# A change to a kernel

A Trainium2 kernel in Tile. Each change is traced through the code before it is run; then its result is given, and at the end why.

## The inputs

From the reference program:

~~~python
D_MODEL = 2048
BATCH = 1
SEQ = 256
DEPTH = 1
MIX_WIDTH = D_MODEL // 2
N_BRANCHES = 3
EPS = 1e-6
CHUNK = 128
GM_WIDTH = MIX_WIDTH
GM_GROUP_CH = 128
GM_GROUPS = GM_WIDTH // GM_GROUP_CH
S5_WIDTH = MIX_WIDTH
S5_GROUP_CH = 16
S5_GROUPS = S5_WIDTH // S5_GROUP_CH
S5_STATE = 64
DT_MIN = 1e-3
DT_MAX = 1e-1
SB_WIDTH = MIX_WIDTH
SB_HEAD_DIM = 128
SB_HEADS = SB_WIDTH // SB_HEAD_DIM
SB_BLOCK = 128
PROJ_COLS = 2 * GM_WIDTH + S5_WIDTH + 3 * SB_WIDTH + N_BRANCHES * D_MODEL
D_FF = 4 * D_MODEL
kernel_name = "hybrid_gated_gmlp_s5_stickbreak"
~~~

The reference program's inputs, by name, type and shape:

~~~text
x: float32 [1, 256, 2048]
norm1_g: float32 [1, 2048]
w_in: float32 [1, 2048, 12288]
b_gate: float32 [1, 3, 2048]
gm_norm_g: float32 [1, 1024]
gm_w_s: float32 [1, 8, 128, 128]
gm_b_s: float32 [1, 8, 128]
s5_lambda_re: float32 [1, 64, 64]
s5_lambda_im: float32 [1, 64, 64]
s5_log_dt: float32 [1, 64]
s5_b_re: float32 [1, 64, 64, 16]
s5_b_im: float32 [1, 64, 64, 16]
s5_c_re: float32 [1, 64, 16, 64]
s5_c_im: float32 [1, 64, 16, 64]
s5_d: float32 [1, 1024]
s5_w_glu: float32 [1, 1024, 1024]
s5_b_glu: float32 [1, 1024]
w_branch: float32 [1, 3, 1024, 2048]
w_out: float32 [1, 2048, 2048]
norm2_g: float32 [1, 2048]
w_mlp_in: float32 [1, 2048, 8192]
w_mlp_out: float32 [1, 8192, 2048]
final_g: float32 [2048]
~~~

## The kernel

This version passes the check below.

~~~python
import math
from contextlib import ExitStack
import numpy as np
import concourse.bass as bass
import concourse.tile as tile
from concourse import mybir
from concourse._compat import with_exitstack
F32 = mybir.dt.float32
F32R = mybir.dt.float32r
I32 = mybir.dt.int32
AF = mybir.ActivationFunctionType
ALU = mybir.AluOpType
AX = mybir.AxisListType
P = 128
D = 2048
T = 256
NT = T // P
KT = D // P
MIX = 1024
MT = MIX // P
FF = 8192
NPAIR = 32
EPS = 1e-6
NACT = 32
NRAW = 4
MANUAL = [getattr(mybir.EngineType, n) for n in ("PE", "DVE", "Activation", "SP")]
UNIT_NS = 2560.0
MAGIC = 12582912.0
C_G1, C_G2, C_BG, C_GM, C_D, C_GLU = 0, 16, 32, 80, 88, 96
NCOLS = 104
class Split:
    def __init__(self, ctx, nkt, name):
        self.ctx, self.name = ctx, name
        self.t = [None] * (nkt // 2)
    def pair(self, i):
        if self.t[i] is None:
            self.t[i] = self.ctx.a4([P, 2, 2, T], F32R, f"{self.name}{i}")
        return self.t[i]
    def hi(self, kt):
        return self.pair(kt // 2)[:, kt % 2, 0, :]
    def lo(self, kt):
        return self.pair(kt // 2)[:, kt % 2, 1, :]
class Ctx:
    pass
class Metered:
    def __init__(self, eng):
        self.eng, self.spent = eng, 0.0
    def __getattr__(self, name):
        fn = getattr(self.eng, name)
        def call(*a, **kw):
            o = kw.get("out", a[0] if a else None)
            n = 1
            for d in o.shape[1:]:
                n *= d
            if name == "tensor_reduce":
                n = 16
            fast = name in ("tensor_scalar", "memset", "tensor_copy")
            self.spent += 65 + n * (0.52 if fast else 1.042)
            return fn(*a, **kw)
        return call
@with_exitstack
def hybrid_trunk(
    ctx: ExitStack,
    tc: tile.TileContext,
    x: bass.AP,
    w_in: bass.AP,
    w_br: bass.AP,
    w_out: bass.AP,
    w_glu: bass.AP,
    w_m1: bass.AP,
    w_m2: bass.AP,
    cols: bass.AP,
    final_g: bass.AP,
    gm_ws: bass.AP,
    gm_bs: bass.AP,
    s5_par: bass.AP,
    s5_b: bass.AP,
    s5_c: bass.AP,
    out: bass.AP,
):
    nc = tc.nc
    V, S, G, PE = Metered(nc.vector), nc.scalar, nc.gpsimd, nc.tensor
    ctx.enter_context(tc.manual_schedule(engines=set(MANUAL)))
    const = ctx.enter_context(tc.tile_pool(name="const", bufs=1))
    acts = ctx.enter_context(tc.tile_pool(name="acts", bufs=NACT))
    wraw = ctx.enter_context(tc.tile_pool(name="wraw", bufs=NRAW))
    whi = ctx.enter_context(tc.tile_pool(name="whi", bufs=4))
    wlo = ctx.enter_context(tc.tile_pool(name="wlo", bufs=4))
    s5w = ctx.enter_context(tc.tile_pool(name="s5w", bufs=2))
    dram = ctx.enter_context(tc.tile_pool(name="dram", bufs=1, space=bass.MemoryType.DRAM))
    ps_mm = ctx.enter_context(tc.tile_pool(name="ps_mm", bufs=4, space=bass.MemoryType.PSUM))
    ps_sd = ctx.enter_context(tc.tile_pool(name="ps_sd", bufs=4, space=bass.MemoryType.PSUM))
    env = Ctx()
    def a4(shape, dt, name):
        return acts.tile(shape, dt, tag="a4", name=name)
    env.a4 = a4
    def cst(shape, name, dt=F32):
        return const.tile(shape, dt, tag=name, name=name)
    def t2k(shape, name):
        return s5w.tile(shape, F32, tag="t2k", name=name)
    def side(name):
        return ps_sd.tile([P, 512], F32, tag="sd", name=name)
    units = []
    def add_units(src, g, k0, k1):
        r = []
        for ku in range(k0, k1):
            r.append(len(units))
            units.append(src[g, ku])
        return r
    plan = []
    for kind, grps in (("s5", (4, 5)), ("q", (6, 7)), ("k", (8, 9)), ("v", (10, 11)),
                       ("vg", (2, 3)), ("u", (0, 1))):
        for i, g in enumerate(grps):
            plan.append((kind, i, add_units(w_in, g, 0, 8)))
    for d in range(4):
        for n in (2, 0):
            plan.append((f"gate{n}", d, add_units(w_in, 12 + 4 * n + d, 0, 8)))
            plan.append((f"br{n}", d, add_units(w_br[n], d, 0, 4)))
    for d in range(4):
        plan.append(("gate1", d, add_units(w_in, 12 + 4 + d, 0, 8)))
    for i in range(2):
        plan.append(("glu", i, add_units(w_glu, i, 0, 4)))
    for d in range(4):
        plan.append(("br1", d, add_units(w_br[1], d, 0, 4)))
    for i in range(4):
        plan.append(("out", i, add_units(w_out, i, 0, 8)))
    for q in range(4):
        for i in range(4):
            plan.append(("m1", (q, i), add_units(w_m1, 4 * q + i, 0, 8)))
        for i in range(4):
            plan.append(("m2", (q, i), add_units(w_m2, i, 8 * q, 8 * q + 8)))
    raws, loaded = [], {}
    def dma_to(n):
        while len(raws) <= min(n, len(units) - 1):
            u = len(raws)
            raw = wraw.tile([P, 2, 512], F32, tag="raw", name=f"raw{u}")
            nc.sync.dma_start(raw, units[u])
            raws.append(raw)
    nconv = [0]
    def conv_to(n, parts=1):
        while nconv[0] <= min(n, len(units) - 1):
            u = nconv[0]
            dma_to(u)
            raw = raws[u]
            raws[u] = None
            if u >= len(units) - 4:
                hi, lo = (a4([P, 2, 512], F32R, f"{n_}{u}") for n_ in ("hi", "lo"))
            else:
                hi = whi.tile([P, 2, 512], F32R, tag="hi", name=f"hi{u}")
                lo = wlo.tile([P, 2, 512], F32R, tag="lo", name=f"lo{u}")
            w = 2 // parts
            for j in range(parts):
                k = slice(j * w, j * w + w)
                S.copy(hi[:, k, :], raw[:, k, :])
                V.tensor_sub(lo[:, k, :], raw[:, k, :], hi[:, k, :].bitcast(F32))
            loaded[u] = (hi, lo)
            nconv[0] += 1
    BAR = "bar"
    tasks = []
    credit = [0.0]
    def pump():
        credit[0] = min(credit[0] + UNIT_NS - V.spent, 2 * UNIT_NS)
        V.spent = 0.0
        for ent in list(tasks):
            while credit[0] > V.spent:
                try:
                    c = next(ent[1])
                except StopIteration:
                    tasks.remove(ent)
                    break
                if c == BAR:
                    break
    def drain(name):
        for ent in list(tasks):
            if ent[0] == name:
                for _ in ent[1]:
                    pass
                tasks.remove(ent)
    def spawn(name, gen, front=True):
        tasks.insert(0 if front else len(tasks), (name, gen))
    slot = [0]
    late = []
    def flush():
        while late and late[0][0] <= slot[0]:
            late.pop(0)[1]()
    def begin_unit(u, lead):
        dma_to(u + 5)
        conv_to(u + lead)
        flush()
        return loaded.pop(u)
    def end_unit():
        pump()
        slot[0] += 1
    def run_T(us, src, evac, lead=3, mid=None, delay=1):
        ps = [ps_mm.tile([P, 2, T], F32, tag="mm", name=f"mm{us[0]}_{b}") for b in range(2)]
        nk = len(us)
        for i, u in enumerate(us):
            hi, lo = begin_unit(u, lead)
            for nb in range(4):
                po = ps[nb // 2][:, nb % 2, :]
                for k in range(2):
                    kt = 2 * i + k
                    wh, wl = (t[:, k, nb * P:(nb + 1) * P] for t in (hi, lo))
                    PE.matmul(po, lhsT=wh, rhs=src.hi(kt), start=kt == 0 and nb % 2 == 0, stop=False)
                    PE.matmul(po, lhsT=wh, rhs=src.lo(kt), start=False, stop=False)
                    PE.matmul(po, lhsT=wl, rhs=src.hi(kt), start=False,
                              stop=kt == 2 * nk - 1 and nb % 2 == 1)
                if nb == 1 and mid is not None:
                    mid(i)
            if i == nk - 1:
                for b in range(2):
                    late.append((slot[0] + delay, lambda b=b: evac(b, ps[b])))
            end_unit()
    def run_N(us, src, evac):
        ps = [ps_mm.tile([P, 512], F32, tag="mm", name=f"mm{us[0]}_{tt}") for tt in range(NT)]
        nk = len(us)
        for i, u in enumerate(us):
            hi, lo = begin_unit(u, 3)
            for tt in range(NT):
                for k in range(2):
                    kt = 2 * i + k
                    xh = src.hi(kt)[:, tt * P:(tt + 1) * P]
                    xl = src.lo(kt)[:, tt * P:(tt + 1) * P]
                    PE.matmul(ps[tt], lhsT=xh, rhs=hi[:, k, :], start=kt == 0, stop=False)
                    PE.matmul(ps[tt], lhsT=xh, rhs=lo[:, k, :], start=False, stop=False)
                    PE.matmul(ps[tt], lhsT=xl, rhs=hi[:, k, :], start=False, stop=kt == 2 * nk - 1)
            if i == nk - 1:
                for tt in range(NT):
                    late.append((slot[0] + 1, lambda tt=tt: evac(tt, ps[tt])))
            end_unit()
    def run_last(us, src, evac):
        w = []
        nk = len(us)
        for tt, c0, c1 in ((0, 0, 512), (1, 0, 256), (1, 256, 512)):
            ps = ps_mm.tile([P, 512], F32, tag="mm", name=f"mml{tt}_{c0}")
            po = ps[:, 0:c1 - c0]
            for kt in range(2 * nk):
                if kt % 2 == 0 and tt == 0:
                    w.append(begin_unit(us[kt // 2], 3))
                    slot[0] += 1
                hi, lo = (t[:, kt % 2, c0:c1] for t in w[kt // 2])
                xh = src.hi(kt)[:, tt * P:(tt + 1) * P]
                xl = src.lo(kt)[:, tt * P:(tt + 1) * P]
                PE.matmul(po, lhsT=xh, rhs=hi, start=kt == 0, stop=False)
                PE.matmul(po, lhsT=xh, rhs=lo, start=False, stop=False)
                PE.matmul(po, lhsT=xl, rhs=hi, start=False, stop=kt == 2 * nk - 1)
            evac(tt, c0, c1, po)
    def inv_rms(ss, n, name):
        w = ss.shape[1]
        s = cst([P, w], name + "_s")
        V.tensor_reduce(out=s, in_=ss, axis=AX.X, op=ALU.add)
        V.tensor_scalar(out=s, in0=s, scalar1=1.0 / n, scalar2=EPS, op0=ALU.mult, op1=ALU.add)
        r = cst([P, w], name + "_r")
        G.tensor_tensor(r, s, mhalf[:, 0:w], ALU.pow)
        return r
    def sumsq(src, acc, junk):
        S.activation(junk, src, AF.Square, accum_out=acc)
    def split1(dst, kt, src):
        S.copy(dst.hi(kt), src)
        V.tensor_sub(dst.lo(kt), src, dst.hi(kt).bitcast(F32))
    def split2(dst, i, src):
        t = dst.pair(i)
        S.copy(t[:, :, 0, :], src)
        V.tensor_sub(t[:, :, 1, :], src, t[:, :, 0, :].bitcast(F32))
    def transposes(chunk, half, name):
        pt = side(name)
        for j in range(2):
            for tt in range(NT):
                PE.transpose(pt[:, j * T + tt * P:j * T + (tt + 1) * P],
                             chunk[:, tt, (2 * half + j) * P:(2 * half + j + 1) * P], ident)
        return pt
    def split_scaled(pt, dst, kt0, gcol):
        for j in range(2):
            kt = kt0 + j
            sc = colv[:, gcol + kt:gcol + kt + 1]
            S.activation(dst.hi(kt), pt[:, j * T:(j + 1) * T], AF.Copy, scale=sc)
            V.scalar_tensor_tensor(out=dst.lo(kt), in0=pt[:, j * T:(j + 1) * T], scalar=sc,
                                   in1=dst.hi(kt).bitcast(F32), op0=ALU.mult, op1=ALU.subtract)
    xt = [a4([P, NT, 512], F32, f"x{c}") for c in range(4)]
    def load_x(c, lo=0, hi=512):
        nc.sync.dma_start(xt[c][:, :, lo:hi],
                          x[:, c * 512 + lo:c * 512 + hi].rearrange("(a p) c -> p a c", p=P))
    load_x(0, 0, 256)
    dma_to(0)
    load_x(0, 256, 512)
    dma_to(1)
    load_x(1)
    dma_to(2)
    load_x(2)
    dma_to(3)
    load_x(3)
    colv = cst([P, NCOLS], "colv")
    S.dma_start(colv, cols)
    par = cst([P, 3, NPAIR], "par")
    S.dma_start(par, s5_par)
    ones = cst([P, P], "ones")
    G.memset(ones, 1.0)
    ident = cst([P, P], "ident")
    G.affine_select(out=ident, in_=ones, pattern=[[1, P]], compare_op=ALU.is_equal,
                    fill=0.0, base=0, channel_multiplier=-1)
    nones = cst([P, P], "nones")
    G.memset(nones, -1.0)
    ntri = cst([P, P], "ntri")
    G.affine_select(out=ntri, in_=nones, pattern=[[-1, P]], compare_op=ALU.is_gt,
                    fill=0.0, base=0, channel_multiplier=1)
    mhalf = cst([P, NT], "mhalf")
    V.memset(mhalf, -0.5)
    xs = Split(env, KT, "xs")
    ss1 = cst([P, NT, 4], "ss1")
    ssv = cst([P, NT, 2], "ssv")
    ss2 = cst([P, NT, 4], "ss2")
    ss3 = cst([P, NT, 5], "ss3")
    V.memset(ss3, 0.0)
    rbc = cst([P, T], "rbc")
    r1 = []
    def x_half(i):
        c, half = divmod(i, 2)
        pt = transposes(xt[c], half, f"xt{i}")
        split_scaled(pt, xs, 2 * i, C_G1)
    def x_mid(i):
        for j in {0: (1,), 1: (2, 3), 3: (4, 5), 5: (6, 7)}.get(i, ()):
            x_half(j)
    def norm1_sums():
        for c in range(4):
            for tt in range(NT):
                sumsq(xt[c][:, tt, :], ss1[:, tt, c:c + 1], xt[c][:, tt, :])
            yield BAR
        yield from norm1_rows()
    def norm1_rows():
        yield BAR
        r1.append(inv_rms(ss1, D, "r1"))
        diag = [t2k([P, P], f"diag{tt}") for tt in range(NT)]
        for tt in range(NT):
            V.tensor_scalar(out=diag[tt], in0=ident, scalar1=r1[0][:, tt:tt + 1], scalar2=None, op0=ALU.mult)
        yield 600
        pr = side("prow")
        for tt in range(NT):
            PE.matmul(pr[:, tt * P:(tt + 1) * P], lhsT=ones, rhs=diag[tt], start=True, stop=True)
        yield BAR
        S.copy(rbc, pr[:, :T])
    s5x = [a4([P, 4, T], F32, f"s5x{i}") for i in range(2)]
    gs = Split(env, MT, "gs")
    ud = dram.tile([P, MT, 2, T], F32R, name="ud")
    bd = dram.tile([P, MT, 2, 2 * P], F32R, name="bd")
    st = {}
    def s5_split_b():
        for i in range(2):
            br = a4([P, 4, 2 * P], F32, f"br{i}")
            S.dma_start(br, s5_b[:, 4 * i:4 * i + 4])
            yield BAR
            yield BAR
            hi = a4([P, 4, 2 * P], F32R, f"bh{i}")
            lo = a4([P, 4, 2 * P], F32R, f"bl{i}")
            S.copy(hi, br)
            V.tensor_sub(lo, br, hi.bitcast(F32))
            yield 1135
            yield BAR
            G.dma_start(bd[:, 4 * i:4 * i + 4, 0, :], hi)
            G.dma_start(bd[:, 4 * i:4 * i + 4, 1, :], lo)
    def s5_split_u(i):
        hi = a4([P, 4, T], F32R, f"uh{i}")
        lo = a4([P, 4, T], F32R, f"ul{i}")
        S.copy(hi, s5x[i])
        V.tensor_sub(lo, s5x[i], hi.bitcast(F32))
        yield 1135
        yield BAR
        G.dma_start(ud[:, 4 * i:4 * i + 4, 0, :], hi)
        G.dma_start(ud[:, 4 * i:4 * i + 4, 1, :], lo)
    def dve_exp(dst, src, name):
        sh = list(src.shape)
        def tmp(n, dt=F32):
            return s5w.tile(sh, dt, tag="e" + n, name=f"{name}_{n}", bufs=1)
        xc, n, r, p, n1 = tmp("x"), tmp("n"), tmp("r"), tmp("p"), tmp("m")
        V.tensor_scalar(out=xc, in0=src, scalar1=-104.0, scalar2=89.0, op0=ALU.max, op1=ALU.min)
        V.tensor_scalar(out=n, in0=xc, scalar1=1.4426950408889634, scalar2=MAGIC, op0=ALU.mult, op1=ALU.add)
        V.tensor_scalar(out=n, in0=n, scalar1=-MAGIC, scalar2=None, op0=ALU.add)
        V.scalar_tensor_tensor(out=r, in0=n, scalar=-0.693359375, in1=xc, op0=ALU.mult, op1=ALU.add)
        V.scalar_tensor_tensor(out=r, in0=n, scalar=2.12194440e-4, in1=r, op0=ALU.mult, op1=ALU.add)
        yield 500
        V.tensor_scalar(out=p, in0=r, scalar1=1.0 / 5040, scalar2=None, op0=ALU.mult)
        for f in (720, 120, 24, 6, 2, 1):
            V.scalar_tensor_tensor(out=p, in0=p, scalar=1.0 / f, in1=r, op0=ALU.add, op1=ALU.mult)
        V.tensor_scalar(out=p, in0=p, scalar1=1.0, scalar2=None, op0=ALU.add)
        yield 800
        V.tensor_scalar(out=n1, in0=n, scalar1=0.5, scalar2=MAGIC, op0=ALU.mult, op1=ALU.add)
        V.tensor_scalar(out=n1, in0=n1, scalar1=-MAGIC, scalar2=None, op0=ALU.add)
        V.tensor_sub(n, n, n1)
        for i, m in enumerate((n1, n)):
            e = tmp(f"i{i}", I32)
            V.tensor_scalar(out=e, in0=m, scalar1=8388608.0, scalar2=127.0 * 8388608.0,
                            op0=ALU.mult, op1=ALU.add)
            V.tensor_mul(p if i == 0 else dst, p, e.bitcast(F32))
        yield 700
    def s5_prep():
        lre, lim, ldt = par[:, 0, :], par[:, 1, :], par[:, 2, :]
        sh = [P, NPAIR]
        def tl(n):
            return cst(sh, "s5_" + n)
        dt, mag, a, b = tl("dt"), tl("mag"), tl("a"), tl("b")
        yield from dve_exp(dt, ldt, "edt")
        V.tensor_mul(a, lre, dt)
        yield from dve_exp(mag, a, "emag")
        V.tensor_mul(a, lim, dt)
        V.tensor_scalar(out=b, in0=a, scalar1=0.15915494309189535, scalar2=MAGIC, op0=ALU.mult, op1=ALU.add)
        V.tensor_scalar(out=b, in0=b, scalar1=-MAGIC, scalar2=None, op0=ALU.add)
        for c in (-6.28125, -0.0019350051879882812, -3.019916050561733e-07):
            V.scalar_tensor_tensor(out=a, in0=b, scalar=c, in1=a, op0=ALU.mult, op1=ALU.add)
        V.tensor_scalar(out=a, in0=a, scalar1=-3.1415925, scalar2=3.1415925, op0=ALU.max, op1=ALU.min)
        cs = cst([P, 2, NPAIR], "s5_cs")
        sh_ = tl("shalf")
        yield 700
        yield BAR
        S.activation(cs[:, 1, :], a, AF.Sin)
        S.activation(sh_, a, AF.Sin, scale=0.5)
        yield BAR
        V.tensor_mul(sh_, sh_, sh_)
        V.tensor_scalar(out=cs[:, 0, :], in0=sh_, scalar1=-2.0, scalar2=1.0, op0=ALU.mult, op1=ALU.add)
        nre, nim, den = tl("nre"), tl("nim"), tl("den")
        V.tensor_mul(nre, mag, cs[:, 0, :])
        V.tensor_scalar(out=nre, in0=nre, scalar1=-1.0, scalar2=None, op0=ALU.add)
        V.tensor_mul(nim, mag, cs[:, 1, :])
        V.tensor_mul(den, lre, lre)
        V.tensor_mul(a, lim, lim)
        V.tensor_add(den, den, a)
        V.reciprocal(den, den)
        yield 1000
        kre, kim = tl("kre"), tl("kim")
        V.tensor_mul(kre, nre, lre)
        V.tensor_mul(a, nim, lim)
        V.tensor_add(kre, kre, a)
        V.tensor_mul(kre, kre, den)
        V.tensor_mul(kim, nim, lre)
        V.tensor_mul(a, nre, lim)
        V.tensor_sub(kim, kim, a)
        V.tensor_mul(kim, kim, den)
        yield 800
        e1 = a4([P, 2, NPAIR, 16], F32, "e1")
        e16 = a4([P, 2, NPAIR, 8], F32, "e16")
        t1 = s5w.tile([P, 2, NPAIR, 8], F32, tag="T1", name="et1", bufs=1)
        t2 = s5w.tile([P, 2, NPAIR, 8], F32, tag="T2", name="et2", bufs=1)
        def unit_len():
            V.tensor_mul(t1[:, :, :, 0], cs, cs)
            V.tensor_add(a, t1[:, 0, :, 0], t1[:, 1, :, 0])
            V.tensor_scalar(out=a, in0=a, scalar1=-0.5, scalar2=1.5, op0=ALU.mult, op1=ALU.add)
            V.tensor_mul(cs, cs, a[:, None, :].to_broadcast([P, 2, NPAIR]))
        unit_len()
        for e, ms in ((e1, (1, 2, 4, 8)), (e16, (1, 2, 4))):
            V.memset(e[:, 0, :, 0:1], 1.0)
            V.memset(e[:, 1, :, 0:1], 0.0)
            for m in ms:
                bc = [P, 2, NPAIR, m]
                v1, v2, e0 = t1[:, :, :, 0:m], t2[:, :, :, 0:m], e[:, :, :, 0:m]
                V.tensor_mul(v1, e0, cs[:, 0:1, :, None].to_broadcast(bc))
                V.tensor_mul(v2, e0, cs[:, 1:2, :, None].to_broadcast(bc))
                V.tensor_sub(e[:, 0, :, m:2 * m], v1[:, 0], v2[:, 1])
                V.tensor_add(e[:, 1, :, m:2 * m], v1[:, 1], v2[:, 0])
                yield 300 + 100 * m
                b2 = [P, 2, NPAIR]
                u1, u2 = t1[:, :, :, 0], t2[:, :, :, 0]
                V.tensor_mul(u1, cs, cs[:, 0:1, :].to_broadcast(b2))
                V.tensor_mul(u2, cs, cs[:, 1:2, :].to_broadcast(b2))
                V.tensor_sub(cs[:, 0, :], u1[:, 0], u2[:, 1])
                V.tensor_add(cs[:, 1, :], u1[:, 1], u2[:, 0])
                unit_len()
                yield 900
        st.update(mag=mag, kre=kre, kim=kim, e1=e1, e16=e16, e128=cs)
    def s5_run():
        mag, kre, kim, e1, e16, e128 = (st[n] for n in ("mag", "kre", "kim", "e1", "e16", "e128"))
        bu_of, cks, cts, st_of, bs_of, tab, py, pbs, tmp = {}, {}, {}, {}, {}, {}, {}, {}, {}
        bdv = bd.rearrange("(i p) h s c -> p h s i c", p=32)
        udv = ud.rearrange("(i p) h s c -> p h s i c", p=32)
        def stack(ch):
            h, c = divmod(ch, 2)
            bs = s5w.tile([P, 2, 2 * P], F32R, tag="bs", name=f"bs{ch}")
            su = s5w.tile([P, 2, T], F32R, tag="su", name=f"su{ch}")
            for blk in range(3):
                rows = slice(32 * blk, 32 * blk + 32)
                G.dma_start(bs[rows], bdv[:, h, blk % 2, 2 * c:2 * c + 2])
                G.dma_start(su[rows], udv[:, h, blk // 2, 2 * c:2 * c + 2])
            bs_of[ch], st_of[ch] = bs, su
            if c == 1:
                ct = s5w.tile([P, 2, 4, 32], F32, tag="ct", name=f"ct{h}", bufs=1)
                S.dma_start(ct, s5_c[:, h])
                cts[h] = ct
        def bu_mm(ch):
            su, bs = st_of.pop(ch), bs_of.pop(ch)
            pbs[ch] = []
            for j in range(2):
                pb = side(f"pb{ch}_{j}")
                for ri in range(2):
                    PE.matmul(pb[:, ri * T:(ri + 1) * T], lhsT=bs[0:96, j, ri * P:(ri + 1) * P],
                              rhs=su[0:96, j, :], start=True, stop=True)
                pbs[ch].append(pb)
        def bu_evac(ch):
            bu = a4([P, 2, 2, T], F32, f"bu{ch}")
            for j, pb in enumerate(pbs.pop(ch)):
                S.copy(bu[:, :, j, :], pb.rearrange("p (r t) -> p r t", r=2))
            bu_of[ch] = bu
        def make_ck(h):
            ct = cts.pop(h)
            ck = s5w.tile([P, 2, 4, 32], F32, tag="ck", name=f"ck{h}")
            u1 = s5w.tile([P, 2, 4, 32], F32, tag="T1", name=f"cu1_{h}", bufs=1)
            u2 = s5w.tile([P, 2, 4, 32], F32, tag="T2", name=f"cu2_{h}", bufs=1)
            js = slice(4 * h, 4 * h + 4)
            bc = [P, 2, 4, 32]
            V.tensor_mul(u1, ct, kre[:, None, js, None].to_broadcast(bc))
            V.tensor_mul(u2, ct, kim[:, None, js, None].to_broadcast(bc))
            V.tensor_sub(ck[:, 0], u1[:, 0], u2[:, 1])
            f = "p j c -> p (j c)"
            V.scalar_tensor_tensor(out=ck[:, 1].rearrange(f), in0=u1[:, 1].rearrange(f), scalar=-1.0,
                                   in1=u2[:, 0].rearrange(f), op0=ALU.mult, op1=ALU.subtract)
            cks[h] = ck
        def table_a(ch):
            j0 = 2 * ch
            cs = tab[ch] = a4([P, 2, 2, T], F32, f"cs{ch}")
            t1 = s5w.tile([P, 2, 2, P], F32, tag="T1", name=f"tt1_{ch}", bufs=1)
            t2 = s5w.tile([P, 2, 2, P], F32, tag="T2", name=f"tt2_{ch}", bufs=1)
            bc = [P, 2, 8, 16]
            def hi_(ri):
                return e16[:, ri, j0:j0 + 2, :, None].to_broadcast(bc)
            def lo_(ri):
                return e1[:, ri, j0:j0 + 2, None, :].to_broadcast(bc)
            def v4(t, ri):
                return t[:, ri].rearrange("p j (a b) -> p j a b", a=8)
            for ri in range(2):
                V.tensor_mul(v4(t1, ri), hi_(0), lo_(ri))
                V.tensor_mul(v4(t2, ri), hi_(1), lo_(ri))
                yield 670
            V.tensor_sub(cs[:, 0, :, 0:P], t1[:, 0], t2[:, 1])
            V.tensor_add(cs[:, 1, :, 0:P], t1[:, 1], t2[:, 0])
            yield 670
        def table_b(ch):
            cs = tab[ch]
            m = tmp[ch] = t2k([P, 2, 2, P], f"td{ch}")
            for j in range(2):
                jj = 2 * ch + j
                for ri in range(2):
                    S.activation(m[:, ri, j, :], cs[:, 1, j, 0:P], AF.Copy, scale=e128[:, 1 - ri, jj:jj + 1])
        def table_c(ch):
            cs, m = tab[ch], tmp.pop(ch)
            for j in range(2):
                jj = 2 * ch + j
                for ri in range(2):
                    V.scalar_tensor_tensor(out=cs[:, ri, j, P:T], in0=cs[:, 0, j, 0:P],
                                           scalar=e128[:, ri, jj:jj + 1], in1=m[:, ri, j, :],
                                           op0=ALU.mult, op1=ALU.add if ri else ALU.subtract)
                yield 400
        def rotate(cs, z, sign):
            t1 = s5w.tile([P, 2, 2, T], F32, tag="T1", name="rt1", bufs=1)
            t2 = s5w.tile([P, 2, 2, T], F32, tag="T2", name="rt2", bufs=1)
            f1 = "p r j t -> p r (j t)"
            bc = [P, 2, 2 * T]
            csf = cs.rearrange(f1)
            zf = z.rearrange(f1)
            V.tensor_mul(t1.rearrange(f1), zf, csf[:, 0:1, :].to_broadcast(bc))
            yield 1135
            V.tensor_mul(t2.rearrange(f1), zf, csf[:, 1:2, :].to_broadcast(bc))
            yield 1135
            if sign > 0:
                V.tensor_sub(z[:, 0], t1[:, 0], t2[:, 1])
                yield 600
                V.tensor_add(z[:, 1], t1[:, 1], t2[:, 0])
                yield 600
            else:
                V.tensor_add(z[:, 0], t1[:, 0], t2[:, 1])
                yield 600
                V.tensor_sub(z[:, 1], t1[:, 1], t2[:, 0])
                yield 600
        def y_mm(h):
            py[h] = side(f"py{h}")
            s = [bu_of.pop(2 * h + c) for c in range(2)]
            for ri in range(2):
                for i in range(4):
                    PE.matmul(py[h][32 * i:32 * i + 32, :T], lhsT=cks[h][:, ri, i, :],
                              rhs=s[i // 2][:, ri, i % 2, :], start=ri == 0, stop=ri == 1,
                              tile_position=(0, 32 * i))
        def y_evac(h):
            y = s5x[h // 4][:, h % 4, :]
            V.scalar_tensor_tensor(out=y, in0=y, scalar=colv[:, C_D + h:C_D + h + 1],
                                   in1=py.pop(h)[:, :T], op0=ALU.mult, op1=ALU.add)
            S.activation(y, y, AF.Gelu_apprx_tanh)
            yield 0
        stack(0)
        yield from table_a(0)
        yield BAR
        stack(1)
        table_b(0)
        yield BAR
        bu_mm(0)
        yield from table_c(0)
        yield BAR
        bu_evac(0)
        for ch in range(16):
            yield BAR
            if ch + 2 < 16:
                stack(ch + 2)
            if ch + 1 < 16:
                bu_mm(ch + 1)
            if ch > 0 and ch % 2 == 0:
                y_mm(ch // 2 - 1)
            yield from rotate(tab[ch], bu_of[ch], -1)
            yield BAR
            if ch + 1 < 16:
                bu_evac(ch + 1)
                yield from table_a(ch + 1)
            if ch > 0 and ch % 2 == 0:
                yield from y_evac(ch // 2 - 1)
            for j in range(2):
                jj = 2 * ch + j
                for ri in range(2):
                    z = bu_of[ch][:, ri, j, :]
                    V.tensor_tensor_scan(out=z, data0=mag[:, jj:jj + 1].to_broadcast([P, T]), data1=z,
                                         initial=0.0, op0=ALU.mult, op1=ALU.add)
                yield 700
            if ch + 1 < 16:
                table_b(ch + 1)
            yield from rotate(tab.pop(ch), bu_of[ch], 1)
            if ch % 2 == 0:
                make_ck(ch // 2)
                yield 1200
            if ch + 1 < 16:
                yield from table_c(ch + 1)
        yield BAR
        y_mm(7)
        yield BAR
        yield from y_evac(7)
        yield BAR
        for i in range(4):
            split2(gs, i, s5x[i // 2][:, 2 * (i % 2):2 * (i % 2) + 2, :])
            yield 0
    qT, kT, vN = [None, None], [None, None], [None, None]
    yc = Split(env, MT, "yc")
    def attention():
        scale = 1.0 / math.sqrt(P)
        fl = "p e b t -> p (e b t)"
        for hb in range(4):
            hs = (2 * hb, 2 * hb + 1)
            pz = []
            for h in hs:
                q, k = qT[h // 4][:, h % 4, :], kT[h // 4][:, h % 4, :]
                p = side(f"pz{h}")
                PE.matmul(p[:, 0:T], lhsT=k[:, 0:P], rhs=q, start=True, stop=True)
                PE.matmul(p[:, T:T + P], lhsT=k[:, P:T], rhs=q[:, P:T], start=True, stop=True)
                pz.append(p)
            yield BAR
            za = a4([P, 2, 3, P], F32, f"za{hb}")
            le = a4([P, 2, 3, P], F32, f"le{hb}")
            for e in range(2):
                S.activation(za[:, e].rearrange("p b t -> p (b t)"), pz[e][:, 0:T + P], AF.Copy, scale=scale)
                G.affine_select(out=za[:, e, 0:3:2, :], in_=za[:, e, 0:3:2, :], pattern=[[0, 2], [1, P]],
                                compare_op=ALU.is_gt, fill=-1e30, base=0, channel_multiplier=-1)
            yield BAR
            sp = a4([P, 2, 3, P], F32, f"sp{hb}")
            zf, lf, sf = za.rearrange(fl), le.rearrange(fl), sp.rearrange(fl)
            S.activation(lf, zf, AF.Abs)
            S.activation(lf, lf, AF.Exp, scale=-1.0)
            S.activation(lf, lf, AF.Ln, bias=1.0)
            yield BAR
            yield BAR
            V.scalar_tensor_tensor(out=sf, in0=zf, scalar=0.0, in1=lf, op0=ALU.max, op1=ALU.add)
            V.scalar_tensor_tensor(out=zf, in0=zf, scalar=0.0, in1=lf, op0=ALU.min, op1=ALU.subtract)
            yield 1700
            yield BAR
            pcs = []
            for e, h in enumerate(hs):
                pc = side(f"pc{h}")
                PE.matmul(pc[:, 0:T], lhsT=ntri, rhs=sp[:, e, 0:2, :].rearrange("p b t -> p (b t)"),
                          start=True, stop=False)
                PE.matmul(pc[:, P:T], lhsT=nones, rhs=sp[:, e, 2, :], start=False, stop=True)
                PE.matmul(pc[:, T:T + P], lhsT=ntri, rhs=sp[:, e, 2, :], start=True, stop=True)
                pcs.append(pc)
            yield BAR
            for e in range(2):
                V.tensor_add(le[:, e].rearrange("p b t -> p (b t)"), pcs[e][:, 0:T + P],
                             za[:, e].rearrange("p b t -> p (b t)"))
            S.activation(lf, lf, AF.Exp)
            yield 1000
            yield BAR
            v = vN[hb // 2]
            pys = []
            for e, h in enumerate(hs):
                p = side(f"pyc{h}")
                c0 = (h % 4) * P
                PE.matmul(p[:, 0:T], lhsT=v[:, 0, c0:c0 + P],
                          rhs=le[:, e, 0:2, :].rearrange("p b t -> p (b t)"), start=True, stop=False)
                PE.matmul(p[:, P:T], lhsT=v[:, 1, c0:c0 + P], rhs=le[:, e, 2, :], start=False, stop=True)
                pys.append(p)
            yield BAR
            for e, h in enumerate(hs):
                split1(yc, h, pys[e][:, 0:T])
            yield 700
    uT, vg = [None, None], [None, None]
    ya = Split(env, MT, "ya")
    gm = {}
    def gmlp_load():
        ws = a4([P, MT, P], F32, "ws")
        S.dma_start(ws, gm_ws)
        bs = a4([P, MT, P], F32, "bs")
        S.dma_start(bs, gm_bs.partition_broadcast(P))
        gm.update(ws=ws, bs=bs)
    def gmlp():
        ws, bs = gm["ws"], gm["bs"]
        G.affine_select(out=ws, in_=ws, pattern=[[0, MT], [1, P]], compare_op=ALU.is_ge, fill=0.0,
                        base=0, channel_multiplier=-1)
        rv = inv_rms(ssv, MIX, "rv")
        yield 200
        yield BAR
        for g in range(2):
            for tt in range(NT):
                V.tensor_scalar(out=vg[g][:, tt, :], in0=vg[g][:, tt, :], scalar1=rv[:, tt:tt + 1],
                                scalar2=None, op0=ALU.mult)
            yield 700
        yield BAR
        while "u" not in gm:
            yield BAR
        for i in range(MT // 2):
            pm = side(f"pm{i}")
            pv = pm.rearrange("p (g c t) -> p g c t", g=2, c=NT)
            for e in range(2):
                g = 2 * i + e
                c0 = (g % 4) * P
                for c in range(NT):
                    PE.matmul(pv[:, e, c, :], lhsT=vg[g // 4][:, c, c0:c0 + P], rhs=ws[:, g, :],
                              start=True, stop=True)
            yield BAR
            m = t2k([P, 2, T], f"gmix{i}")
            for e in range(2):
                g = 2 * i + e
                V.scalar_tensor_tensor(out=m[:, e, :].rearrange("p (c t) -> p c t", c=NT), in0=pv[:, e],
                                       scalar=colv[:, C_GM + g:C_GM + g + 1],
                                       in1=bs[:, g:g + 1, :].to_broadcast([P, NT, P]),
                                       op0=ALU.mult, op1=ALU.add)
            g = 2 * i
            V.tensor_mul(m, m, uT[g // 4][:, g % 4:g % 4 + 2, :])
            yield 1300
            split2(ya, i, m)
            yield 600
    merged, gate, x2, st2, ffs, fg = {}, {}, [], {}, {}, []
    yb = Split(env, MT, "yb")
    ms = Split(env, KT, "ms")
    xs2 = Split(env, KT, "xz")
    def finish(tt):
        r = inv_rms(ss3[:, tt:tt + 1, :], D, f"r3_{tt}")
        for c in range(4):
            v = x2[c][:, tt, :]
            if c % 2 == 0:
                V.tensor_scalar(out=v, in0=v, scalar1=r, scalar2=None, op0=ALU.mult)
            else:
                S.activation(v, v, AF.Copy, scale=r)
            (nc.sync if c % 2 == 0 else nc.scalar).dma_start(
                out[tt * P:(tt + 1) * P, c * 512:(c + 1) * 512], v)
    b2t = [P, 2, T]
    rb = rbc[:, None, :].to_broadcast(b2t)
    def do_proj(kind, i, us):
        dsts = {"s5": s5x, "q": qT, "k": kT, "u": uT}[kind]
        def ev(b, ps):
            if dsts[i] is None:
                dsts[i] = a4([P, 4, T], F32, f"{kind}{i}")
            dst = dsts[i]
            o = dst[:, 2 * b:2 * b + 2, :]
            V.tensor_mul(o, ps, rb)
            if kind == "u":
                S.activation(o, o, AF.Gelu_apprx_tanh)
                if i == 1 and b == 1:
                    gm["u"] = True
            if kind == "s5" and b == 1:
                spawn(f"su{i}", s5_split_u(i))
                if i == 1:
                    spawn("s5", s5_go(), front=False)
        run_T(us, xs, ev)
    def s5_go():
        while any(n in ("s5p", "s5b", "su0", "su1") for n, _ in tasks):
            yield BAR
        for _ in range(3):
            yield BAR
        yield from s5_run()
    def do_nat(kind, i, us):
        dsts = vN if kind == "v" else vg
        def ev(tt, ps):
            if tt == 0:
                dsts[i] = a4([P, NT, 512], F32, f"{kind}{i}")
            dst = dsts[i]
            S.activation(dst[:, tt, :], ps, AF.Gelu_apprx_tanh if kind == "vg" else AF.Copy,
                         scale=r1[0][:, tt:tt + 1])
            if kind == "vg":
                sumsq(dst[:, tt, :], ssv[:, tt, i:i + 1], ps)
            if i == 1 and tt == 1:
                spawn(*(("att", attention()) if kind == "v" else ("gmlp", gmlp(), False)))
        if kind == "vg" and i == 1:
            gmlp_load()
        run_N(us, xs, ev)
    def do_gate(n, d, us):
        def ev(b, ps):
            if b == 0:
                gate[n, d] = a4([P, 4, T], F32, f"gate{n}_{d}")
            gt = gate[n, d]
            V.tensor_mul(gt[:, 2 * b:2 * b + 2, :], ps, rb)
            for nb in (2 * b, 2 * b + 1):
                c = C_BG + 16 * n + 4 * d + nb
                S.activation(gt[:, nb, :], gt[:, nb, :], AF.Sigmoid, bias=colv[:, c:c + 1])
        run_T(us, xs, ev)
    def do_branch(n, d, us):
        if n != 1:
            drain({2: "att", 0: "gmlp"}[n])
        def ev(b, ps):
            gt = gate[n, d]
            if n == 2:
                merged[d] = gt
            g = gt[:, 2 * b:2 * b + 2, :]
            m = merged[d][:, 2 * b:2 * b + 2, :]
            V.tensor_mul(g, g, ps)
            if n != 2:
                V.tensor_add(m, m, g)
            if n == 1:
                split2(ms, 2 * d + b, m)
        run_T(us, {2: yc, 0: ya, 1: yb}[n], ev)
    def do_glu(i, us):
        if i == 0:
            drain("s5")
        def ev(b, ps):
            t = t2k([P, 2, T], f"glu{i}_{b}")
            for e in range(2):
                c = C_GLU + 4 * i + 2 * b + e
                S.activation(t[:, e, :], ps[:, e, :], AF.Sigmoid, bias=colv[:, c:c + 1])
            V.tensor_mul(t, t, s5x[i][:, 2 * b:2 * b + 2, :])
            split2(yb, 2 * i + b, t)
        run_T(us, gs, ev)
    def do_out(c, us):
        t = a4([P, NT, 512], F32, f"x2_{c}")
        S.dma_start(t, x[:, c * 512:(c + 1) * 512].rearrange("(a p) c -> p a c", p=P))
        x2.append(t)
        def ev(tt, ps):
            V.tensor_add(t[:, tt, :], t[:, tt, :], ps)
            sumsq(t[:, tt, :], ss2[:, tt, c:c + 1], ps)
            if tt == 1:
                spawn(f"tr{c}", tr())
                if c == 3:
                    spawn("r2", rr(), front=False)
        def tr():
            yield BAR
            pts = [transposes(t, half, f"zt{c}_{half}") for half in range(2)]
            yield BAR
            for half in range(2):
                split_scaled(pts[half], xs2, 4 * c + 2 * half, C_G2)
                yield 800
        def rr():
            r2 = inv_rms(ss2, D, "r2")
            rsq = st2["rsq"] = cst([P, NT], "rsq")
            yield BAR
            V.tensor_mul(rsq, r2, r2)
        run_N(us, ms, ev)
    def do_m1(q, i, us):
        if i == 0:
            ffs[q] = Split(env, 16, f"ff{q}_")
        def ev(b, ps):
            t = t2k([P, 2, T], f"relu{q}_{i}_{b}")
            S.activation(t, ps, AF.Relu)
            V.tensor_mul(t, t, t)
            split2(ffs[q], 2 * i + b, t)
        run_T(us, xs2, ev)
    def do_m2(q, c, us):
        if q == 3 and c == 0:
            for j in range(2):
                f = a4([P, 2, 512], F32, f"fg{j}")
                S.dma_start(f, final_g[j * 1024:(j + 1) * 1024].rearrange("(a c) -> a c", a=2)
                            .partition_broadcast(P))
                fg.extend((f[:, 0, :], f[:, 1, :]))
        def ev_at(tt, c0, c1, ps):
            v = x2[c][:, tt, c0:c1]
            V.scalar_tensor_tensor(out=v, in0=ps, scalar=st2["rsq"][:, tt:tt + 1], in1=v,
                                   op0=ALU.mult, op1=ALU.add)
            if q == 3:
                part = c + (c0 > 0)
                sumsq(v, ss3[:, tt, part:part + 1], ps)
                V.tensor_mul(v, v, fg[c][:, c0:c1])
                if c == 3 and c1 == 512:
                    finish(tt)
        if (q, c) == (3, 3):
            run_last(us, ffs[q], ev_at)
        else:
            run_N(us, ffs[q], lambda tt, ps: ev_at(tt, 0, 512, ps))
    for kind, arg, us in plan:
        if kind == "s5" and arg == 0:
            x_half(0)
            conv_to(0, parts=2)
            def ev0(b, ps):
                V.tensor_mul(s5x[0][:, 2 * b:2 * b + 2, :], ps, rb)
                if b == 1:
                    spawn("su0", s5_split_u(0))
            def mid0(i):
                x_mid(i)
                conv_to(max(i + 1, {6: 8, 7: 9}.get(i, 0)))
                if i == 6:
                    spawn("rows", norm1_sums())
                if i == 7:
                    spawn("s5p", s5_prep(), front=False)
                    spawn("s5b", s5_split_b(), front=False)
            run_T(us, xs, ev0, lead=0, mid=mid0, delay=6)
        elif kind in ("s5", "q", "k", "u"):
            do_proj(kind, arg, us)
        elif kind in ("v", "vg"):
            do_nat(kind, arg, us)
        elif kind.startswith("gate"):
            do_gate(int(kind[4]), arg, us)
        elif kind.startswith("br"):
            do_branch(int(kind[2]), arg, us)
        elif kind == "glu":
            do_glu(arg, us)
        elif kind == "out":
            do_out(arg, us)
        elif kind == "m1":
            do_m1(*arg, us)
        else:
            do_m2(*arg, us)
def _tiles(w):
    k, n = w.shape
    return np.ascontiguousarray(w.reshape(k // 256, 2, P, n // 512, 512).transpose(3, 0, 2, 1, 4))
def _cols(v):
    return v.reshape(-1, P).T
def _layout(x, norm1_g, w_in, b_gate, gm_norm_g, gm_w_s, gm_b_s, s5_lambda_re, s5_lambda_im, s5_log_dt,
            s5_b_re, s5_b_im, s5_c_re, s5_c_im, s5_d, s5_w_glu, s5_b_glu, w_branch, w_out, norm2_g,
            w_mlp_in, w_mlp_out, final_g):
    a = {}
    a["x"] = x.reshape(T, D)
    a["w_in"] = _tiles(w_in[0])
    a["w_br"] = np.stack([_tiles(w_branch[0, n]) for n in range(3)])
    a["w_out"] = _tiles(w_out[0])
    a["w_glu"] = _tiles(s5_w_glu[0])
    a["w_m1"] = _tiles(w_mlp_in[0])
    a["w_m2"] = _tiles(w_mlp_out[0])
    a["cols"] = np.concatenate([_cols(norm1_g[0]), _cols(norm2_g[0]), _cols(b_gate[0]), _cols(gm_norm_g[0]),
                                _cols(s5_d[0]), _cols(s5_b_glu[0])], axis=1)
    a["final_g"] = final_g
    a["gm_ws"] = gm_w_s[0].transpose(2, 0, 1)
    a["gm_bs"] = gm_b_s[0]
    def states(v):
        return v.reshape(NPAIR, P).T
    par = np.empty((P, 3, NPAIR), np.float32)
    par[:, 0] = states(s5_lambda_re[0])
    par[:, 1] = states(s5_lambda_im[0])
    par[:, 2] = states(np.broadcast_to(s5_log_dt[0][:, None], (64, 64)))
    a["s5_par"] = par
    b = np.zeros((4, 2, 16, 8, 2, 2, 64), np.float32)
    c = np.zeros((2, 64, 8, 2, 4, 2, 16), np.float32)
    for ri, (bb, cc) in enumerate(((s5_b_re, s5_c_re), (s5_b_im, s5_c_im))):
        bb = bb[0].reshape(8, 4, 2, 64, 16)
        cc = cc[0].reshape(8, 4, 2, 16, 64)
        for r in range(2):
            b[:, r, :, :, ri, r, :] = bb[:, :, r].transpose(1, 3, 0, 2)
            c[r, :, :, ri, :, r, :] = cc[:, :, r].transpose(3, 0, 1, 2)
    a["s5_b"] = b.reshape(P, 8, 2 * P)
    a["s5_c"] = c.reshape(P, 8, 2, 4, 32)
    return {n: np.ascontiguousarray(v) for n, v in a.items()}
def kernel(**inputs):
    import concourse.bacc as _bacc
    from concourse.bass_utils import run_bass_kernel_spmd as _run
    nc = _bacc.Bacc("TRN2", target_bir_lowering=False, num_devices=1)
    arrays = {f"in_{n}": v for n, v in _layout(**{n: np.asarray(v) for n, v in inputs.items()}).items()}
    args = {n[3:]: nc.dram_tensor(n, v.shape, mybir.dt.from_np(v.dtype), kind="ExternalInput").ap()
            for n, v in arrays.items()}
    args["out"] = nc.dram_tensor("out_0", (T, D), F32, kind="ExternalOutput").ap()
    with tile.TileContext(nc) as tc:
        hybrid_trunk(tc, **args)
    r = _run(nc, [arrays], core_ids=[0])
    return r.results[0]["out_0"].reshape(1, T, D)
~~~

## The check

Each version is built for the chip and then run in the instruction-level simulator with its race detector on. The run must end, and the outputs must be finite and agree with the reference within bounds. A version can fail by a data race, a semaphore race, a deadlock, NaN or inf, wrong values, a read of memory that it has not written, or a refusal by the build. The simulator fills memory that was never written with NaN and refuses most reads of bytes that still belong to an earlier tile. Tile gives a tile its slot at its first write; tiles of one tag take their slots in the order in which the code first writes them, while other ready work may be reordered; a deadlock over slots is found when the kernel is built.

## Change 1, to the kernel above

~~~diff
--- before.py
+++ after.py
@@ -55,7 +55,7 @@
             if name == "tensor_reduce":
                 n = 16
             fast = name in ("tensor_scalar", "memset", "tensor_copy")
-            self.spent += 65 + n * (0.52 if fast else 1.042)
+            self.spent += (180 if n <= 128 else 65) + n * (0.52 if fast else 1.042)
             return fn(*a, **kw)
         return call
 @with_exitstack
@@ -200,13 +200,17 @@
                 po = ps[nb // 2][:, nb % 2, :]
                 for k in range(2):
                     kt = 2 * i + k
-                    wh, wl = (t[:, k, nb * P:(nb + 1) * P] for t in (hi, lo))
+                    wh = hi[:, k, nb * P:(nb + 1) * P]
                     PE.matmul(po, lhsT=wh, rhs=src.hi(kt), start=kt == 0 and nb % 2 == 0, stop=False)
                     PE.matmul(po, lhsT=wh, rhs=src.lo(kt), start=False, stop=False)
-                    PE.matmul(po, lhsT=wl, rhs=src.hi(kt), start=False,
-                              stop=kt == 2 * nk - 1 and nb % 2 == 1)
                 if nb == 1 and mid is not None:
                     mid(i)
+            for nb in range(4):
+                po = ps[nb // 2][:, nb % 2, :]
+                for k in range(2):
+                    kt = 2 * i + k
+                    PE.matmul(po, lhsT=lo[:, k, nb * P:(nb + 1) * P], rhs=src.hi(kt), start=False,
+                              stop=kt == 2 * nk - 1 and nb % 2 == 1)
             if i == nk - 1:
                 for b in range(2):
                     late.append((slot[0] + delay, lambda b=b: evac(b, ps[b])))
@@ -216,14 +220,18 @@
         nk = len(us)
         for i, u in enumerate(us):
             hi, lo = begin_unit(u, 3)
-            for tt in range(NT):
-                for k in range(2):
-                    kt = 2 * i + k
-                    xh = src.hi(kt)[:, tt * P:(tt + 1) * P]
-                    xl = src.lo(kt)[:, tt * P:(tt + 1) * P]
-                    PE.matmul(ps[tt], lhsT=xh, rhs=hi[:, k, :], start=kt == 0, stop=False)
-                    PE.matmul(ps[tt], lhsT=xh, rhs=lo[:, k, :], start=False, stop=False)
-                    PE.matmul(ps[tt], lhsT=xl, rhs=hi[:, k, :], start=False, stop=kt == 2 * nk - 1)
+            for part in range(2):
+                for tt in range(NT):
+                    for k in range(2):
+                        kt = 2 * i + k
+                        xh = src.hi(kt)[:, tt * P:(tt + 1) * P]
+                        xl = src.lo(kt)[:, tt * P:(tt + 1) * P]
+                        if part == 0:
+                            PE.matmul(ps[tt], lhsT=xh, rhs=hi[:, k, :], start=kt == 0, stop=False)
+                            PE.matmul(ps[tt], lhsT=xl, rhs=hi[:, k, :], start=False, stop=False)
+                        else:
+                            PE.matmul(ps[tt], lhsT=xh, rhs=lo[:, k, :], start=False,
+                                      stop=kt == 2 * nk - 1)
             if i == nk - 1:
                 for tt in range(NT):
                     late.append((slot[0] + 1, lambda tt=tt: evac(tt, ps[tt])))
@@ -263,18 +271,20 @@
         S.copy(t[:, :, 0, :], src)
         V.tensor_sub(t[:, :, 1, :], src, t[:, :, 0, :].bitcast(F32))
     def transposes(chunk, half, name):
-        pt = side(name)
+        pts = []
         for j in range(2):
+            pt = side(f"{name}_{j}")
             for tt in range(NT):
-                PE.transpose(pt[:, j * T + tt * P:j * T + (tt + 1) * P],
+                PE.transpose(pt[:, tt * P:(tt + 1) * P],
                              chunk[:, tt, (2 * half + j) * P:(2 * half + j + 1) * P], ident)
-        return pt
-    def split_scaled(pt, dst, kt0, gcol):
-        for j in range(2):
+            pts.append(pt)
+        return pts
+    def split_scaled(pts, dst, kt0, gcol):
+        for j, pt in enumerate(pts):
             kt = kt0 + j
             sc = colv[:, gcol + kt:gcol + kt + 1]
-            S.activation(dst.hi(kt), pt[:, j * T:(j + 1) * T], AF.Copy, scale=sc)
-            V.scalar_tensor_tensor(out=dst.lo(kt), in0=pt[:, j * T:(j + 1) * T], scalar=sc,
+            S.activation(dst.hi(kt), pt[:, :T], AF.Copy, scale=sc)
+            V.scalar_tensor_tensor(out=dst.lo(kt), in0=pt[:, :T], scalar=sc,
                                    in1=dst.hi(kt).bitcast(F32), op0=ALU.mult, op1=ALU.subtract)
     xt = [a4([P, NT, 512], F32, f"x{c}") for c in range(4)]
     def load_x(c, lo=0, hi=512):
@@ -289,6 +299,9 @@
     load_x(2)
     dma_to(3)
     load_x(3)
+    mhalf = cst([P, NT], "mhalf")
+    V.memset(mhalf, -0.5)
+    S.copy(cst([P, NT], "warm"), mhalf)
     colv = cst([P, NCOLS], "colv")
     S.dma_start(colv, cols)
     par = cst([P, 3, NPAIR], "par")
@@ -303,8 +316,6 @@
     ntri = cst([P, P], "ntri")
     G.affine_select(out=ntri, in_=nones, pattern=[[-1, P]], compare_op=ALU.is_gt,
                     fill=0.0, base=0, channel_multiplier=1)
-    mhalf = cst([P, NT], "mhalf")
-    V.memset(mhalf, -0.5)
     xs = Split(env, KT, "xs")
     ss1 = cst([P, NT, 4], "ss1")
     ssv = cst([P, NT, 2], "ssv")
@@ -317,9 +328,6 @@
         c, half = divmod(i, 2)
         pt = transposes(xt[c], half, f"xt{i}")
         split_scaled(pt, xs, 2 * i, C_G1)
-    def x_mid(i):
-        for j in {0: (1,), 1: (2, 3), 3: (4, 5), 5: (6, 7)}.get(i, ()):
-            x_half(j)
     def norm1_sums():
         for c in range(4):
             for tt in range(NT):
@@ -329,6 +337,7 @@
     def norm1_rows():
         yield BAR
         r1.append(inv_rms(ss1, D, "r1"))
+        yield BAR
         diag = [t2k([P, P], f"diag{tt}") for tt in range(NT)]
         for tt in range(NT):
             V.tensor_scalar(out=diag[tt], in0=ident, scalar1=r1[0][:, tt:tt + 1], scalar2=None, op0=ALU.mult)
@@ -837,11 +846,11 @@
                 if c == 3:
                     spawn("r2", rr(), front=False)
         def tr():
-            yield BAR
-            pts = [transposes(t, half, f"zt{c}_{half}") for half in range(2)]
-            yield BAR
             for half in range(2):
-                split_scaled(pts[half], xs2, 4 * c + 2 * half, C_G2)
+                yield BAR
+                pts = transposes(t, half, f"zt{c}_{half}")
+                yield BAR
+                split_scaled(pts, xs2, 4 * c + 2 * half, C_G2)
                 yield 800
         def rr():
             r2 = inv_rms(ss2, D, "r2")
@@ -888,8 +897,13 @@
                 if b == 1:
                     spawn("su0", s5_split_u(0))
             def mid0(i):
-                x_mid(i)
-                conv_to(max(i + 1, {6: 8, 7: 9}.get(i, 0)))
+                if i == 0:
+                    x_half(1)
+                elif i in (1, 3, 5):
+                    x_half(i + 1)
+                    conv_to(i + 1)
+                    x_half(i + 2)
+                conv_to(max(i + 1, {4: 6, 5: 7, 6: 8, 7: 10}.get(i, 0)))
                 if i == 6:
                     spawn("rows", norm1_sums())
                 if i == 7:
~~~

### Trace

1. The diff in order.
 - `Metered` charges 180 rather than 65 for `n <= 128`. Only the pacing in `pump` changes.
 - `run_T`: the `lo`-weight matmuls move to a second loop over nb, after `mid(i)`. Banks are `ps[0]`, `ps[1]`, tag "mm".
 - `run_N`: two parts, with the hi-weight products first and the lo-weight products second.
 - `transposes`/`split_scaled`: two "sd" tiles per call, each using columns 0:256.
 - `mhalf` is created earlier, and a `warm` constant is copied from it on ScalarE.
 - `x_mid` is removed; its calls go into `mid0`, with new `conv_to` targets.
 - `norm1_rows` gains a `yield BAR` after `inv_rms`.
 - `tr` does one half at a time.

2. `run_T` accumulation. For kt=0, nb=0 starts bank `ps[0]` and nb=1 goes in with start=False. The skill page on PSUM says that `first_mm` clears the bits of the whole bank, and that a matmul without it overwrites where the bit is clear. So nb=1 columns are overwritten first and accumulated after. The lo products come later with start=False and add. For nb=2,3 the same holds in `ps[1]`. At i=0 no second start touches either bank: kt=1 has start False. The last stop falls on kt=15, nb 1 and 3, in the lo loop. The sum has the same three products, so this one is sound.

3. `run_N`. At i=0, part 0, tt=0, k=0 has start=True with `rhs=hi`; all others are False. Part 1 adds `xh*lo`. Stop falls on the final kt in part 1, the last write to each `ps[tt]`. `xl*hi` is present in part 0, so nothing is lost.

4. Do the weight slots survive the new `conv_to` targets? Tags "hi" and "lo" have 4 slots. First group, mids: i=0 converts 1; i=1 converts 2; i=2 converts 3; i=3 converts 4; i=4 converts 5 and 6; i=5 converts 7; i=6 converts 8; i=7 converts 9 and 10. Unit 6 takes the slot of unit 2, unit 8 that of 4, and unit 10 that of 6, whose two matmul loops were both issued at i=6. Live at i=7 are 7, 8, 9 and 10, exactly four. Then `begin_unit(8, 3)` converts 11 into unit 7's slot, after both its loops. No cyclic wait arises.

5. Raw slots. `dma_to(u + 5)` at i=4 issues raw9 into raw5's slot, freed by the conversion in mid 4. At i=7 raw12 takes raw8's slot, converted in mid 6. `conv_to(10)` needs raw10, issued at i=5, into raw6's slot, converted at i=4. These resolve.

6. Are the activations ready? Pair i holds kt 2i and 2i+1 and comes from `x_half(i)`. `x_half(0)` precedes the group; mid 0 gives 1, mid 1 gives 2 and 3, mid 3 gives 4 and 5, mid 5 gives 6 and 7. Each unit i reads pair i, written earlier in program order. Two "sd" tiles per half and two halves fill four slots, and `split_scaled` frees each pair before later transposes need it.

7. `mhalf` is written by VectorE before the ScalarE `S.copy(cst([P, NT], "warm"), mhalf)`, and `inv_rms` still finds the name. Legal operands, tiny size.

8. The new `yield BAR` in `norm1_rows`: does `rbc` still get written before its first reader? Its writer is `S.copy(rbc, pr[:, :T])`, the last statement of that generator. Its first reader is `ev0`: `V.tensor_mul(s5x[0][...], ps, rb)`, with `rb` a view of `rbc`.
 Reader time: at i=7, `late.append((slot[0] + delay, ...))` with slot 7 and delay=6 gives 13. `flush` runs in `begin_unit`, so both evacuations are emitted at the start of slot 13, ahead of that slot's `pump`.
 Writer time: "rows" is spawned in mid at i=6; the first pump that can resume it is at the end of slot 6. `if c == BAR: break` allows one BAR per pump at most:
 - slot 6: sums c=0, BAR
 - slot 7: c=1, BAR
 - slot 8: c=2, BAR
 - slot 9: c=3, BAR
 - slot 10: entry of `norm1_rows`, BAR
 - slot 11: `inv_rms`, new BAR
 - slot 12: diag, 600, the `pr` matmuls, BAR
 - slot 13, at `end_unit`: `S.copy(rbc, ...)`.

9. Is the comparison off by one? `end_unit` does `pump()` and then `slot[0] += 1`, so the pump of slot 12 is the last one before the flush of slot 13. Without the added BAR, slot 11 would hold `inv_rms`, diag and matmuls, and slot 12 the copy, one pump ahead of the reader. With it, the copy is emitted after the read.

10. Could something hasten the generator? Credit can only postpone a resumption, and the raised charge of 180 can only make that worse. `drain` is never called with "rows". No other statement writes `rbc`; `rbc = cst([P, T], "rbc")` only creates it. So in program order the `V.tensor_mul` of `ev0` reads a constant tile that nobody has written. Dependencies are tracked from the order of the code, so the later ScalarE copy becomes a write after the read and cannot feed it. That holds on every schedule.

11. Remaining places. `tr` now spans four BARs per chunk. The last chunk's halves reach xs2 pairs 6 and 7 (kt 12 to 15). c=3's evacuation at tt=1 is emitted one slot after the out group ends, at the start of the first m1 unit (i=0). Transposes of half 0 need a second resumption: pump i=0 BAR, i=1 transposes, i=2 split for pair 6, and if credit allows BAR, i=3 transposes, i=4 split for pair 7. Unit i=6 reads pair 6 and i=7 reads pair 7, so this is in time unless credit stalls it.

12. Weighing: step 8 is certain and is met early, at slot 13, before the `tr` question. The bytes of `rbc` have no earlier writer, so the read is of a never-written tile, whether the build or the simulator stops on it. NaN would be the downstream form of the same fault, and ranks second. The forecast is a failure by a read of unwritten memory.

Verdict before the run: it reads memory that it has not written, or goes out of bounds (chance of passing: 3 in 100).

### Result

The version read memory that it had not written, or went out of bounds.

~~~text
RuntimeError: Attempt to read data for sbuf tensor rbc_121 (id: 26) accessed memory that's uninitialized
~~~

## Trying a fix

Step 8 found this fault: `rbc_121` is the `rbc` that `ev0` reads at slot 13 before the copy, delayed by the `yield BAR` after `inv_rms`. The read must follow the writer whatever the credit, so `ev0` should finish "rows" first; the new BAR can stay.

~~~diff
--- before.py
+++ after.py
@@ -894,4 +894,5 @@
             conv_to(0, parts=2)
             def ev0(b, ps):
+                drain("rows")
                 V.tensor_mul(s5x[0][:, 2 * b:2 * b + 2, :], ps, rb)
                 if b == 1:
~~~

With b=0, `drain` emits what is left of "rows", by slot 13 only `S.copy(rbc, ...)`, before the first `V.tensor_mul`; with b=1 it does nothing. The copy waits only on `pr` matmuls issued in slot 12 and adds nothing to `V.spent`, so the other tasks keep their pacing and no tile is added. A second fault that the stopped run never reached remains possible, but steps 2 to 7 and 11 look sound, so a pass is expected. Chance of passing: 88 in 100.

The patched version passed the check.

The pass bears out the cause, and no second fault showed; the patched version was not run on a chip. The patch cures the fault: `drain("rows")` puts the copy before its reader in program order, whatever the credit. It keeps all of the change, the new `yield BAR` included, and gives up only the metering of what is left of that task.

## Why change 1 failed

The deciding rule is that emission order makes the dependencies, as step 10 of the trace says, so a later write cannot feed an earlier read. Before the change nothing explicit tied the reader to its writer: a lead of one pump protected it. A chip would be harmed (not run): `ev0` would scale by leftover SBUF bytes, giving wrong `s5x[0]`.

The trace in hindsight. Steps 8 to 10 decided it. Step 8's slot for the copy leaves out the credit: the two multiplies of `ev0` and the work of `s5_prep` take the credit below zero at slot 13's pump, so the copy comes later still, and the order found is the same. Step 3 is false where it says "all others are False": `start=kt == 0` is also True for tt=1, k=0, on `ps[1]`; the sums stay sound, since each bank gets one start. The error settles the doubt left in step 12: a read check stopped the run, not NaN in an output. Step 11's question about `tr` is no fault by its own count, and the patched version passed with that code unchanged.

To carry over. When a yield is added to a cooperatively pumped generator ahead of a statement that writes a tile, count its resumptions, and the credit that can postpone them, against the point where the first reader is emitted, including whether the flush precedes the pump within a slot; or let the reader drain the generator first.
